# A change to a kernel

A Trainium2 kernel in raw Bass. Each change is traced through the code before it is run; then its result is given, and at the end why.

## The inputs

From the reference program:

~~~python
D_MODEL = 1024
BATCH = 1
SEQ = 512
DEPTH = 2
N_MIXERS = 2
HEAD_DIM_A = 64
DIL_GROUPS = ((128, 1), (512, 4), (2048, 16))
HEADS_PER_GROUP_A = 6
N_HEADS_A = HEADS_PER_GROUP_A * len(DIL_GROUPS)
WIDTH_A = N_HEADS_A * HEAD_DIM_A
N_BUCKETS = 32
T5_MAX_DISTANCE = 1024
N_HEADS_B = 16
QK_NOPE_DIM = 64
QK_ROPE_DIM = 32
V_HEAD_DIM = 64
Q_LORA_RANK = 256
KV_LORA_RANK = 128
WIDTH_B = N_HEADS_B * V_HEAD_DIM
IN_B = Q_LORA_RANK + KV_LORA_RANK + QK_ROPE_DIM + WIDTH_B
ROPE_THETA = 10000.0
Q_BLOCK = 128
DEPTH_A = (DEPTH + N_MIXERS - 1) // N_MIXERS
DEPTH_B = DEPTH // N_MIXERS
DEEPNORM_ALPHA = (2.0 * DEPTH) ** 0.25
DEEPNORM_BETA = (8.0 * DEPTH) ** -0.25
LN_EPS = 1e-5
RMS_EPS = 1e-6
NEG_INF = -1e30
N_META = 16
D_RNN = D_MODEL
LRU_HEADS = 16
LRU_HEAD_DIM = D_RNN // LRU_HEADS
CONV_A = 4
LRU_C = 8.0
D_CONV = D_MODEL
CONV_B = 3
N_GROUPS = 4
EXPERTS_PER_GROUP = 8
N_EXPERTS = N_GROUPS * EXPERTS_PER_GROUP
TOP_K = 2
D_EXPERT = D_MODEL // 2
BLK = 128
def setup_inputs(seed=0):
    out = dict(first_inputs(seed))
    for name, value in second_inputs(seed + 1).items():
        if name != "x":
            out[name + "_2"] = value
    return out
def setup_inputs(seed=0):
    import zlib
    import numpy as np
    out = dict(_drawn_inputs(seed))
    spreads = {}
    factors = {'c': 2.848,
     'rel_bias': 8.0,
     'ada_b': 8.0,
     'a_w_in': 4.845,
     'a_w_out': 6.33,
     'b_w_in': 2.958,
     'b_q_norm': 8.0,
     'b_w_uq': 8.0,
     'b_kv_norm': 8.0,
     'b_w_out': 2.967,
     'lru_conv_b_2': 3.353,
     'lru_b_a_2': 41.419,
     'lru_b_i_2': 21.352,
     'moe_b_group_2': 5.532,
     'moe_b_expert_2': 17.858}
    for name, (base, spread) in spreads.items():
        noise = np.random.default_rng([zlib.crc32(name.encode()), seed]).standard_normal(out[name].shape)
        drawn = base * np.exp(spread * noise) if base else spread * noise
        out[name] = __import__('jax').numpy.asarray(drawn.astype(out[name].dtype))
    for name, factor in factors.items():
        out[name] = (out[name] * factor).astype(out[name].dtype)
    return out
~~~

## The kernel

This version passes the check below. Parts that the changes do not touch are left out, as marked.

~~~python
from contextlib import ExitStack
import numpy as np
import concourse.bass as bass
from concourse import mybir
F32 = mybir.dt.float32
BF16 = mybir.dt.bfloat16
I32 = mybir.dt.int32
U32 = mybir.dt.uint32
ALU = mybir.AluOpType
ACT = mybir.ActivationFunctionType
AX = mybir.AxisListType
P = 128
D = 1024
DC = D // P
S = 512
NT = S // P
# ... lines 17 to 28 left out
HB = 16
QL, KVL, ROPE = 256, 128, 32
NOPE = 64
QW = NOPE + ROPE
SCALE_B = float(QW) ** -0.5
NE = 32
# ... lines 35 to 38 left out
CAP = 128
NOVER = 8
NBLK = NE + NOVER
EMPTY = 1 << 20
# ... lines 43 to 53 left out
def constants():
# ... lines 55 to 57 left out
        step = dil // 4 if g == 2 else 1
# ... lines 59 to 71 left out
    rot = np.stack([np.concatenate([cos, cos]), np.concatenate([-sin, sin])], axis=1).astype(np.float32)
# ... lines 73 to 89 left out
TURN = {k: n for n, k in enumerate(STREAM)}
# ... lines 91 to 97 left out
SC0 = P
def with_router(out, l, order):
# ... lines 100 to 106 stand in the diff
    for u in range(36):
        j += FILL_A.get(u, [])
    for g in range(3):
        j += [f"negmax{g}", f"den{g}"]
# ... lines 111 to 118 stand in the diff
        j += [f"uy_{c}", f"ux_{c}"] + ([f"ra_{c - 1}", f"ri_{c - 1}"] if c else [])
    j += ["ra_7", "ri_7"]
# ... lines 121 to 135 left out
JOBS = plan_jobs()
JOB = {n: i for i, n in enumerate(JOBS)}
assert len(JOB) == len(JOBS)
UNITS_A = [(0, h, n) for h in range(HPG) for n in range(NT)] + [(g, h, None) for g in (1, 2) for h in range(HPG)]
NUA = len(UNITS_A)
NUB = HB * NT
def build(nc, a, out):
    with ExitStack() as ctx:
        def sb(name, shape, dt=F32):
            return ctx.enter_context(nc.sbuf_tensor(name, shape, dt))
        def sem(name):
            return ctx.enter_context(nc.semaphore(name))
        ring = sb("ring", [P, SLABS * SLAB])
        arena = sb("arena", [P, 24576])
# ... lines 150 to 153 left out
        before = sb("before", [P, P], BF16)
# ... lines 155 to 157 left out
        mod = sb("mod", [P, 2, 24])
        lamc = sb("lamc", [P, 4, DC])
        half_b = sb("half_b", [P, 2, DC])
        spec = sb("spec", [P, 64])
        expert_of = arena[:, 24528:24560]
        group_of = sb("group_of", [P, NE])
        negm = sb("negm", [P, GROUPS, NT, HPG])
# ... lines 165 to 172 stand in the diff
        over_i = sb("over_i", [1, 16], I32)
        gates = sb("gates", [P, 2, 5])
        ps = ctx.enter_context(nc.psum_tensor("ps", [P, 8, 512], F32))
        def at(o, n):
            return arena[:, o:o + n]
        X = at(0, 5 * D).rearrange("p (t d) -> p t d", d=D)
        HT = at(5120, DC * TM).rearrange("p (c t) -> p c t", t=TM)
        R0 = 9344
# ... lines 181 to 187 left out
        q_g = [at(qkv_at[g % 2], GC * S).rearrange("p (c t) -> p c t", t=S) for g in range(GROUPS)]
        k_g = [at(qkv_at[g % 2] + 1536, GC * S).rearrange("p (c t) -> p c t", t=S) for g in range(GROUPS)]
        v_g = [at(qkv_at[g % 2] + 3072, NT * GW).rearrange("p (t f) -> p t f", f=GW) for g in range(GROUPS)]
        sg_a = at(qkv_at[1], 9 * S).rearrange("p (c t) -> p c t", t=S)
        rows_m = at(R0 + 9216, 3 * S).rearrange("p (g t) -> p g t", t=S)
        rows_d = at(R0 + 10752, 3 * S).rearrange("p (g t) -> p g t", t=S)
        rows_t = at(R0 + 12288, S)
# ... lines 195 to 205 stand in the diff
        pT_b = [at(4096, 512), at(R0 + 14592, 512)]
        oT_b = HT[:, :, META:TM]
# ... lines 208 to 229 left out
        RT = R0 + 13136
        elm = at(RT, 5 * NE).rearrange("p (t n) -> p t n", n=NE)
        oh1 = at(RT + 160, 5 * NE).rearrange("p (t n) -> p t n", n=NE)
        oh2 = at(RT + 320, 5 * NE).rearrange("p (t n) -> p t n", n=NE)
        adr = at(RT + 480, 5 * NE).rearrange("p (t n) -> p t n", n=NE)
        tq = at(RT + 640, 5 * NE).rearrange("p (t n) -> p t n", n=NE)
        ohb = at(RT + 800, 80).bitcast(BF16).rearrange("p (t n) -> p t n", n=NE)
        g8 = at(RT + 880, 40).rearrange("p (t n) -> p t n", n=8)
        e8 = at(RT + 920, 40).rearrange("p (t n) -> p t n", n=8)
        gi8 = at(RT + 960, 40).bitcast(U32).rearrange("p (t n) -> p t n", n=8)
# ... lines 240 to 246 stand in the diff
        brow = at(R0 + 256, 1536).rearrange("p (g i) -> p g i", g=3)
        bsel = at(R0 + 1792, 1536).rearrange("p (g i) -> p g i", g=3)
        relb = at(R0 + 3328, 18)
        hsel = lnp[0:HPG, 0, 0:GC * P].rearrange("p (c f) -> p c f", f=P)
        meta_x = X[:, 4, :]
        def dram(name, shape, dt=F32):
            return nc.dram_tensor(name, shape, dt, kind="Internal").ap()
        bvec = dram("bias_vectors", [HPG, 3, 512])
# ... lines 255 to 266 stand in the diff
        vec_own, act_own = sem("vec_own"), sem("act_own")
# ... lines 268 to 273 left out
        scores_ready, scores_read = sem("scores_ready"), sem("scores_read")
        max_ready, probs_ready = sem("max_ready"), sem("probs_ready")
        pt_ready, pt_copied, pv_done, o_copied = (sem(n) for n in ("pt_ready", "pt_copied", "pv_done", "o_copied"))
# ... lines 277 to 280 left out
        qr_ready, kr_ready, head_ready, vB_ready = (sem(n) for n in ("qr_ready", "kr_ready", "head_ready", "vB_ready"))
# ... lines 282 to 285 left out
        u_copied, r_tanh, s_ready, i_tanh, root_ready = (sem(n) for n in ("u_copied", "r_tanh", "s_ready", "i_tanh", "root_ready"))
# ... lines 287 to 295 stand in the diff
            sem(n) for n in ("gate_ready", "up_ready", "tanh_ready", "hb_ready", "y_ready", "yo_ready"))
# ... lines 297 to 311 left out
        def rows_of(tile):
            return META if tile == 4 else P
# ... lines 314 to 318 left out
        def taken(eng, name):
            eng.wait_ge(proj_free[JOB[name] % 2], JOB[name] // 2 + 1)
# ... lines 321 to 325 left out
        def done(eng, name):
            eng.wait_ge(proj_done, JOB[name] + 1)
# ... lines 328 to 331 left out
        def spread(ap, at_dim, n):
            dims = [list(x) for x in ap.ap]
            return bass.AP(ap.tensor, ap.offset, dims[:at_dim] + [[0, n]] + dims[at_dim:])
# ... lines 335 to 347 left out
        def consumed(turn):
# ... lines 349 to 352 left out
            last = {
                "ada": lambda: f"mod{l}_{s}",
# ... lines 355 to 361 stand in the diff
                "sc_in": lambda: f"{('bg', 'cg', 'cv')[s[0]]}_{3 + 4 * s[1]}",
                "sc_out": lambda: "outD_3",
            }[kind]()
            return proj_done, JOB[last] + 1
        def source(kind, l, s):
# ... lines 367 to 376 left out
            if kind == "win_b":
                lo = (0, 416, 928)[s]
# ... lines 379 to 403 left out
        def _(sp):
# ... lines 405 to 409 left out
            def experts(l):
                base = TURN[("expert", l, (0, 0))]
                for pair in (0, None):
                    if pair == 0:
                        for r in range(6):
                            sp.wait_ge(*consumed(base + r - SLABS))
                            sp.dma_start(expert_slab(base + r, r % 3), expert_source(l, r // 3, r % 3))\
                              .then_inc(slab_landed[(base + r) % SLABS], 16)
                    else:
                        with sp.Fori(1, NE // 2) as i:
                            for r in range(6):
                                used = (gate_ready, up_ready, y_ready)[r % 3]
                                sp.wait_ge(used, NE * l + i * 2 + (r // 3 - 1))
                                sp.dma_start(expert_slab(base + r, r % 3), expert_source(l, i * 2 + r // 3, r % 3))\
                                  .then_inc(slab_landed[(base + r) % SLABS], 16)
# ... lines 425 to 428 left out
                for j in range(NOVER):
                    with sp.If(n_over > j):
# ... lines 431 to 433 left out
                        for w in range(3):
                            sp.dma_start(expert_slab(base + w, w), expert_source(l, e, w)).then_inc(o["w"], 16)
# ... lines 436 to 449 left out
        def _(pe):
            count = [0]
            def begin(name):
                n = count[0]
                assert JOBS[n] == name, (JOBS[n], name)
                if n >= 2:
                    pe.wait_ge(proj_free[n % 2], n // 2)
                return ps[:, 2 * (n % 2), :], ps[:, 2 * (n % 2) + 1, :]
            def end(ins):
                ins.then_inc(proj_done, 1)
                count[0] += 1
            def product(dst, pairs):
                for i, (w, m) in enumerate(pairs):
                    ins = pe.matmul(dst, w, m, start=i == 0, stop=i == len(pairs) - 1)
                return ins
# ... lines 465 to 490 left out
            def router(l):
                def tile(t):
# ... lines 493 to 496 left out
                    b0, _ = begin(f"router{l}_{t}")
                    end(product(b0[0:rows_of(t), 0:36], [(HT[:, k, tokens(t)], rw[:, l, k, :]) for k in range(DC)]))
                return tile
            def feature_major(name, w, cols_, moving, m=P, n=DC):
                b0, b1 = begin(name)
# ... lines 502 to 508 left out
            def token_major(name, tile, y, parts):
                b0, b1 = begin(name)
# ... lines 511 to 514 left out
            def modulation(l, s):
                acc = slab(TURN[("ada", l, s)])[:, 0:512]
                pe.wait_ge(mod_sum, 6 * l + s + 1)
                b0, _ = begin(f"mod{l}_{s}")
# ... lines 519 to 521 left out
            def gate_rows(l):
                pe.wait_ge(diag_ready, l + 1)
                b0, b1 = begin(f"gateb{l}")
# ... lines 525 to 528 left out
            b0, _ = begin("params")
            end(pe.transpose(b0[:, 0:NROWS], prow[0:NROWS, :], ident[0:NROWS, 0:NROWS]))
            b0, _ = begin("taps")
# ... lines 532 to 535 left out
            for g in range(3):
                b0, _ = begin(f"toep{g}")
# ... lines 538 to 543 left out
            def qkv(g, i):
# ... lines 545 to 553 left out
                else:
                    n = i - 6
                    b0, _ = begin(f"qkv{g}_{i}")
# ... lines 557 to 564 left out
            def scores_a(u):
# ... lines 566 to 572 left out
                lo, c = 64 * (h % 2), h // 2
# ... lines 574 to 581 left out
                ins.then_inc(scores_ready, 1)
            def width_a(u):
                g, _, n = UNITS_A[u]
# ... lines 585 to 629 left out
            pe.wait_ge(probs_ready, NUA)
            for g in range(3):
                for name, src in (("negmax", negm), ("den", den)):
                    b0, _ = begin(f"{name}{g}")
# ... lines 634 to 637 left out
            for c in range(9):
                b0, _ = begin(f"fac_{c}")
# ... lines 640 to 646 left out
            pe.wait_ge(pt_copied, NUA)
# ... lines 648 to 656 left out
            b0, _ = begin("rms0")
            end(product(b0, [(ones[:], sgB[:, 0, :]), (ones[:], sgB[:, 1, :])]))
            b0, _ = begin("rms1")
# ... lines 660 to 665 left out
            wv = wkv.rearrange("p (h x f) -> p h x f", h=HB, x=2)
            wq = shaped(tq_, 2, HB * QW)
            pe.wait_ge(lat_ready, 3)
            for t in range(NT):
                b0, b1 = begin(f"vB_{t}")
# ... lines 671 to 714 stand in the diff
                U = NUA + u
                pe.wait_ge(pt_copied, U + 1)
                pair = h // 2 + 9
                if h % 2 == 0 and t == 0:
                    pe.wait_ge(o_copied, pair - 1)
# ... lines 720 to 734 stand in the diff
                    pv_b(u - 3)
            pe.wait_ge(pt_copied, NUA + NUB)
# ... lines 737 to 745 left out
            def lru_gates(c):
                pe.wait_ge(bd_in[c % 2], 16 * 4 * (c // 2 + 1))
                pe.wait_ge(xc_ready, c + 1)
                for i, name in enumerate(("ra", "ri")):
                    b0, b1 = begin(f"{name}_{c}")
# ... lines 751 to 765 left out
            out_and_turn(3, 2, (4, 0, 1, 2, 3), lambda t: token_major(f"outC_{t}", t, lambda k: yT[:, k, tokens(t)],
                                                                      [(shaped(turns[k // 4], 4, D), k % 4) for k in range(DC)]),
                         router(0))
            def route(l):
                tiles = range(5 if l == 0 else 4)
                pe.wait_ge(onehot_ready, l + 1)
                b0, _ = begin(f"ranks{l}")
# ... lines 773 to 778 stand in the diff
                for c in range(DC):
                    ins = pe.transpose(ps[:, c // 4, P * (c % 4):P * (c % 4 + 1)], xe[par][:, P * c:P * (c + 1)], ident[:])
                ins.then_inc(xe_used, 1)
            def up_down(w, src, dst):
                for f in range(FC):
                    ins = product(dst[:, P * f:P * (f + 1)], [(w[:, k, P * f:P * (f + 1)], src[:, k, :]) for k in range(DC)])
# ... lines 785 to 808 left out
            def over_blocks(l):
                o, base = ov[l], TURN[("expert", l, (0, 0))]
                pe.wait_ge(route_ready, l + 1)
                n_over = pe.value_load(over_i[0:1, 8:9], min_val=0, max_val=NOVER)
                for j in range(NOVER):
                    with pe.If(n_over > j):
# ... lines 815 to 820 left out
                        up_down(expert_slab(base, 0), xeT[0], ps[:, 2, :]).then_inc(o["g"], 1)
                        up_down(expert_slab(base + 1, 1), xeT[0], ps[:, 3, :]).then_inc(o["g"], 1)
                        pe.wait_ge(o["h"], j + 1)
                        down(expert_slab(base + 2, 2), 0).then_inc(o["y"], 1)
# ... lines 825 to 827 left out
            def experts(l):
                base = TURN[("expert", l, (0, 0))]
                pe.wait_ge(proj_free[0], (count[0] + 1) // 2)
                pe.wait_ge(proj_free[1], count[0] // 2)
# ... lines 832 to 874 left out
        def job_bank(name, n=512):
            return ps[:, bank(name), 0:n]
# ... lines 877 to 885 left out
        def _(act):
            own = [0]
            def mark(ins):
                own[0] += 1
                ins.then_inc(act_own, 1)
            def settle():
                act.wait_ge(act_own, own[0])
            def free(ins, name):
                ins.then_inc(proj_free[JOB[name] % 2], 1)
# ... lines 895 to 898 left out
            act.dma_start(relb[0:NB, :], a["rel_bias"]).then_inc(consts_in, 16)
# ... lines 900 to 940 left out
            def qkv_out(g, i):
# ... lines 942 to 945 left out
                if i < 6:
                    dst = (q_g if i < 3 else k_g)[g][:, i % 3, :]
                    src = job_bank(name)
                    if g:
                        dst, src = tiles4(dst), by_residue(src)
# ... lines 951 to 953 left out
            def silu_tanh(name, dst, n=512):
                done(act, name)
                act.activation(dst, job_bank(name, n), ACT.Tanh, scale=0.5).then_inc(silu_ready, 1)
            def pt_copy(U, pT):
# ... lines 958 to 961 left out
                act.activation(pT[U % 2][:, 0:w], ps[:, (6, 1)[U % 2], 0:w], ACT.Copy).then_inc(pt_copied, 1)
# ... lines 963 to 991 left out
            act.activation(at(R0 + 9216, 3 * S)[0:HPG, :], at(R0 + 9216, 3 * S)[0:HPG, :], ACT.Exp).then_inc(fac_exp, 1)
            normed_and_turned(1, 0, range(NT))
            for c in range(3):
# ... lines 995 to 1002 stand in the diff
            act.wait_ge(x1_out, 64)
            for t in range(NT):
                done(act, f"vB_{t}")
# ... lines 1006 to 1019 stand in the diff
                    act.wait_ge(max_ready, U + 1)
# ... lines 1021 to 1028 stand in the diff
            normed_and_turned(2, 1, range(NT))
            def lru_decay(c):
                if c >= 2:
                    act.wait_ge(yT_ready, c - 1)
                for name, dst, hbias in ((f"ra_{c}", sT, 0), (f"ri_{c}", gx, 1)):
                    done(act, name)
# ... lines 1035 to 1056 left out
            def xet_copy(E, par, first=False):
# ... lines 1058 to 1060 left out
                act.activation(xeT[par], ps[:, 0:2, :].rearrange("p a (b c) -> p (a b) c", c=P), ACT.Copy).then_inc(xet_copied, 1)
            def expert(l, e, par, with_next=True):
# ... lines 1063 to 1073 left out
                act.activation(halves(yo[par]), ps[:, 6:8, :], ACT.Copy).then_inc(yo_ready, 1)
            def experts(l):
# ... lines 1076 to 1086 left out
                for j in range(NOVER):
                    with act.If(n_over > j):
                        act.wait_ge(o["xt"], j + 1)
                        act.activation(xeT[0], ps[:, 0:2, :].rearrange("p a (b c) -> p (a b) c", c=P), ACT.Copy).then_inc(o["xc"], 1)
# ... lines 1091 to 1097 left out
                        act.activation(halves(yo[0]), ps[:, 6:8, :], ACT.Copy).then_inc(o["yo"], 1)
                    with act.Else():
                        act.nop()
            def route(l):
                act.wait_ge(pg_in, l + 1)
                mark(act.activation(adr[:, :, 0:NG], adr[:, :, 0:NG], ACT.Exp))
                act.activation(sm[:, 5, :], sm[:, 4, :], ACT.Exp).then_inc(pg_exp, 1)
# ... lines 1105 to 1118 left out
        def _(vec):
            own = [0]
            def mark(ins):
                own[0] += 1
                ins.then_inc(vec_own, 1)
            def settle():
                vec.wait_ge(vec_own, own[0])
            def step(ins):
                mark(ins)
                settle()
            def free(ins, name):
                ins.then_inc(proj_free[JOB[name] % 2], 1)
# ... lines 1131 to 1257 left out
            def o_copy_a(pair):
                vec.wait_ge(pv_done, O_LAST[pair] + 1)
                g = pair // 3
                src, dst = ps[:, (7, 3)[pair % 2], :], oT_a[:, pair, :]
                if g:
                    src, dst = tiles4(src), by_residue(dst)
# ... lines 1264 to 1297 left out
            vec.tensor_tensor(m_, spread(t_, 1, 3), m_, ALU.subtract).then_inc(fac_in, 1)
# ... lines 1299 to 1303 left out
            vec.tensor_tensor(m_, m_, spread(s_, 1, 3), ALU.mult).then_inc(factors_ready, 1)
# ... lines 1305 to 1352 left out
            SWAP = [(i + 16) % 32 for i in range(32)]
# ... lines 1354 to 1360 left out
            vec.tensor_tensor(krB[0:32, :], tmpB[0][0:32, :], tmpB[1][0:32, :], ALU.add).then_inc(kr_ready, 1)
            vec.wait_ge(kr_ready, 1)
            for i, width in enumerate((QL, KVL)):
                done(vec, f"rms{i}")
                free(vec.tensor_scalar(tmpB[i], job_bank(f"rms{i}"), 1.0 / width, RMS_EPS, ALU.mult, ALU.add), f"rms{i}")
            gate_copy(1)
            vec.wait_ge(rms_sd, 2)
            for i in range(2):
                mark(vec.reciprocal(tmpB[i], tmpB[i]))
            settle()
# ... lines 1371 to 1390 stand in the diff
                vec.tensor_scalar(nmax[:, 4 + U % 4:5 + U % 4], nmax[:, U % 4:U % 4 + 1], SCALE_B, None, ALU.mult).then_inc(max_ready, 1)
# ... lines 1392 to 1395 left out
            def o_copy_b(pair):
# ... lines 1397 to 1407 stand in the diff
            vec.wait_ge(x1_back, 16)
# ... lines 1409 to 1411 left out
            settle()
# ... lines 1413 to 1445 left out
            def route(l):
                tiles = range(5 if l == 0 else 4)
# ... lines 1448 to 1469 left out
                vec.tensor_tensor(sm[:, 4, :], e8[:, :, 1], e8[:, :, 0], ALU.subtract).then_inc(pg_in, 1)
# ... lines 1471 to 1480 left out
                vec.tensor_tensor(ohb[:, 0:4, :], oh1[:, 0:4, :], oh2[:, 0:4, :], ALU.add).then_inc(onehot_ready, 1)
                vec.wait_ge(pg_exp, l + 1)
# ... lines 1483 to 1488 left out
                b = job_bank(name)
                nt = 5 if l == 0 else 4
                c = b[:, 0:NE * nt].rearrange("p (t n) -> p t n", n=NE)
                A, T_ = adr[:, 0:nt, :], tq[:, 0:nt, :]
                mark(vec.tensor_copy(cnt[:, 0, :], b[:, 160:192]))
                mark(vec.tensor_copy(load_i, b[0:1, 160:192]))
# ... lines 1495 to 1502 stand in the diff
                step(vec.tensor_tensor_scan(cnt[:, 2, :], cnt[:, 1, :], cnt[:, 3, :], 0.0, ALU.add, ALU.add))
                step(vec.tensor_tensor(cnt[:, 0, :], cnt[:, 2, :], cnt[:, 1, :], ALU.subtract))
# ... lines 1505 to 1525 stand in the diff
                vec.wait_ge(tanh_ready, E + 1)
# ... lines 1527 to 1555 left out
            def alpha(l):
                vec.wait_ge(h_out, 16 * (5 if l == 0 else 9))
                for t in range(5 if l == 0 else 4):
                    r = rows_of(t)
                    vec.tensor_scalar(X[0:r, t, :], X[0:r, t, :], ALPHA, None, ALU.mult).then_inc(alpha_done, 1)
# ... lines 1561 to 1594 left out
        def _(pool):
            own = [0]
            def mark(ins):
                own[0] += 1
                ins.then_inc(pool_own, 1)
            def settle():
                pool.wait_ge(pool_own, own[0])
# ... lines 1602 to 1604 left out
            settle()
            pool.affine_select(out=ident[:], in_=ident[:], compare_op=ALU.not_equal, fill=1.0, base=0,
                               pattern=[[-1, P]], channel_multiplier=1).then_inc(pool_set, 1)
            pool.memset(ones_h[:], 1.0).then_inc(pool_set, 1)
            pool.affine_select(out=before[:], in_=before[:], compare_op=ALU.is_gt, fill=0.0, base=0,
                               pattern=[[1, P]], channel_multiplier=-1).then_inc(pool_set, 1)
# ... lines 1611 to 1623 stand in the diff
            pool.wait_ge(bvec_out, 16)
            pool.dma_start(bias0, bass.AP(bvec.tensor, 0, [[1, P], [1536, HPG], [1, 384]])).then_inc(toep_in, 16)
            for g in (1, 2):
                pool.dma_start(bias12[g - 1], bass.AP(bvec.tensor, 512 * g + P, [[1, P], [1536, HPG], [1, P]])).then_inc(toep_in, 16)
            LNP = [(a["ln_g"][0], a["ln_b"][0]), (a["ln_g"][1], a["ln_b"][1])] + [
                (a["ln_g_2"][l, i], a["ln_b_2"][l, i]) for l in range(2) for i in range(2)]
            def load_lnp(l):
                for i in range(2):
                    v = LNP[l][i]
                    pool.dma_start(lnp[:, i, :], bass.AP(v.tensor, v.offset, [[0, P], [1, D]])).then_inc(lnp_in, 16)
# ... lines 1634 to 1647 left out
            pool.wait_ge(pv_done, NUA)
            pool.dma_start(X[:, 0:NT, :], a["x"][0].rearrange("(t p) d -> p t d", p=P)).then_inc(x_back, 16)
            pool.wait_ge(factors_ready, 1)
            pool.wait_ge(lnp_in, 32)
            for t in range(NT):
                affine(0, t)
                pool.dma_start(x1_d[P * t:P * (t + 1), :], X[:, t, :]).then_inc(x1_out, 16)
            pool.dma_start(rot, a["rotary"]).then_inc(rot_in, 16)
            load_lnp(1)
            pool.wait_ge(pv_done, NUA + NUB)
            pool.wait_ge(x1_out, 64)
            pool.dma_start(X[:, 0:NT, :], x1_d.rearrange("(t p) d -> p t d", p=P)).then_inc(x1_back, 16)
# ... lines 1660 to 1673 left out
                affine(1, t)
            load_lnp(2)
# ... lines 1676 to 1681 stand in the diff
                vg, ve = a["moe_b_group_2"][l], a["moe_b_expert_2"][l]
                pool.dma_start(rb[:, l, 0:NG], bass.AP(vg.tensor, vg.offset, [[0, P], [1, NG]])).then_inc(rw_in, 16)
                pool.dma_start(rb[:, l, NG:36], bass.AP(ve.tensor, ve.offset, [[0, P], [1, NE]])).then_inc(rw_in, 16)
            def rows_out(l, t):
                r0 = P * t
                pool.dma_start(h_d[l][r0:r0 + rows_of(t), :], X[0:rows_of(t), t, :]).then_inc(h_out, 16)
# ... lines 1688 to 1693 left out
            def gather(l, e):
# ... lines 1695 to 1697 left out
                def rows(n):
                    pool.indirect_dma_start(out=xe[e % 2][0:n], out_offset=None, in_=h_d[l],
                                            in_offset=bass.IndirectOffsetOnAxis(ap=slot_tok[0:n, e:e + 1], axis=0),
                                            bounds_check=(TM if l == 0 else S) - 1, oob_is_err=False).then_inc(xe_landed[e % 2], 16)
                by_load(e, rows)
            def scatter(l, e):
                pool.wait_ge(yo_ready, NE * l + e + 1)
                def rows(n):
                    pool.indirect_dma_start(out=ya_d[l], out_offset=bass.IndirectOffsetOnAxis(ap=slot_ids[0:n, e:e + 1], axis=0),
                                            in_=yo[e % 2][0:n], in_offset=None, bounds_check=2 * (TM if l == 0 else S) - 1,
                                            oob_is_err=False).then_inc(yo_sent[e % 2], 16)
# ... lines 1709 to 1723 stand in the diff
                gather(l, 0)
# ... lines 1725 to 1733 left out
                for j in range(NOVER):
                    with pool.If(n_over > j):
                        b = NE + j
                        pool.indirect_dma_start(out=xe[0], out_offset=None, in_=h_d[l],
                                                in_offset=bass.IndirectOffsetOnAxis(ap=slot_tok[:, b:b + 1], axis=0),
                                                bounds_check=(TM if l == 0 else S) - 1, oob_is_err=False).then_inc(o["x"], 16)
# ... lines 1740 to 1746 left out
            def combined(l, order):
# ... lines 1748 to 1752 left out
                for t in order:
                    affine(3 + 2 * l, t)
                    if l == 1:
                        pool.dma_start(out[0, P * t:P * (t + 1), :], X[:, t, :]).then_inc(out_sent, 16)
# ... lines 1757 to 1794 left out
~~~

## The check

Each version is built for the chip and then run in the instruction-level simulator with its race detector on. The run must end, and the outputs must be finite and agree with the reference within bounds. A version can fail by a data race, a semaphore race, a deadlock, NaN or inf, wrong values, a read of memory that it has not written, or a refusal by the build. The simulator fills memory that was never written with NaN and refuses most reads of bytes that still belong to an earlier tile. The race detector takes semaphore waits and drains, with what follows from them, as order. Queue order serves between TensorE's matmuls and transposes, except in the row-tile case below; on another engine it does not order a compute instruction's write after an earlier compute instruction's read, whatever the distance. It also counts as data races, when nothing orders them, two engines on one PSUM bank and 32-partition quadrant, reads included; two matmuls from different row tiles of one tiling mode into one bank and quadrant; and two Pool instructions in which different Q7 cores both read or both write the same 16 partitions, the cores being counted from each operand's start partition. A wait on an engine's compute instruction covers its earlier compute instructions. Most reads of SBUF or PSUM bytes last written under another tensor's name are refused, padding included.

## Change 1, to the kernel above

~~~diff
--- before.py
+++ after.py
@@ -100,7 +100,7 @@
     j = []
     for i, t in enumerate(order):
         j += [f"{out}_{t}"] + ([f"router{l}_{order[i - 2]}"] if i > 1 else [])
-    return j + [f"router{l}_{t}" for t in order[-2:]] + [f"ranks{l}"]
+    return j + [f"router{l}_{t}" for t in order[-2:]] + [f"ranks{l}", f"table{l}"]
 def plan_jobs():
     j = ["params", "taps", "mod0_0"] + [f"toep{g}" for g in range(3)] + [f"mod0_{s}" for s in range(1, 6)]
     j += [f"qkv0_{i}" for i in range(10)]
@@ -111,8 +111,8 @@
     j += [f"fac_{c}" for c in range(9)]
     j += [f"outA_{t}" for t in range(NT)]
     j += [f"lat_{c}" for c in range(4)] + ["rms0", "rms1"] + ["gateb1"] + [f"vB_{t}" for t in range(NT)]
-    j += [f"qr_{i}" for i in range(4)] + [f"sgB_{c}" for c in range(DC)] + ["qn_0", "kn_0", "qn_1", "kn_1"]
-    for h in range(2, 8):
+    j += [f"sgB_{c}" for c in range(DC)]
+    for h in range(HB):
         j += [f"qn_{h}", f"kn_{h}"]
     j += [f"outB_{t}" for t in range(NT)]
     for c in range(DC):
@@ -165,8 +165,6 @@
         den = sb("den", [P, GROUPS, NT, HPG])
         nmax = sb("nmax", [P, 8])
         dsum = sb("dsum", [P, 8])
-        slots_i = sb("slots_i", [P, 10], I32)
-        assign_id = sb("assign_id", [P, 10], I32)
         slot_ids = arena[:, 24448:24488].bitcast(I32)
         slot_tok = arena[:, 24488:24528].bitcast(I32)
         load_i = mod[0:1].rearrange("p l n -> p (l n)")[:, 0:NE].bitcast(I32)
@@ -195,11 +193,11 @@
         rows_s = at(R0 + 12800, S)
         vB = at(0, NT * D).rearrange("p (t f) -> p t f", f=D)
         sgB = at(R0, DC * S).rearrange("p (c t) -> p c t", t=S)
-        qrB = at(R0 + 4096, 4 * S).rearrange("p (c t) -> p c t", t=S)
+        qB = [at(R0 + 4096 + 512 * i, S) for i in range(4)]
+        kB = [at(R0 + 8192 + 512 * i, S) for i in range(4)]
+        q_swap = at(R0 + 10240, S)
         krB = at(R0 + 6144, S)
         latB = at(R0 + 6656, 3 * S).rearrange("p (c t) -> p c t", t=S)
-        qnB = [at(R0 + 8192 + 512 * i, S) for i in range(3)]
-        knB = [at(R0 + 9728 + 512 * i, S) for i in range(3)]
         rot = at(R0 + 11264, 2 * S).rearrange("p (c t) -> p c t", t=S)
         tmpB = [at(R0 + 12288, S), at(R0 + 12800, S)]
         sp_b = sp_a
@@ -240,7 +238,15 @@
         ei8 = at(RT + 1000, 40).bitcast(U32).rearrange("p (t n) -> p t n", n=8)
         sm = at(RT + 1040, 80).rearrange("p (n t) -> p n t", t=5)
         cnt = at(RT + 1120, 4 * NE).rearrange("p (n e) -> p n e", e=NE)
-        slf = at(RT + 1248, 10).rearrange("p (t k) -> p t k", k=2)
+        row_of = at(R0 + 8192, 10).rearrange("p (t k) -> p t k", k=2)
+        block_of = at(R0 + 8208, 10).rearrange("p (t k) -> p t k", k=2)
+        picked = at(R0 + 8224, 2 * 5 * NE).rearrange("p (k t n) -> p k t n", k=2, n=NE)
+        blk = at(R0 + 8544, 5 * NE).rearrange("p (t n) -> p t n", n=NE)
+        emptied = at(R0 + 8704, NBLK)
+        row_hot = at(R0 + 8960, 10 * CAP).rearrange("p (i r) -> p i r", r=CAP)
+        block_hot = at(R0 + 10240, 10 * NBLK).rearrange("p (i b) -> p i b", b=NBLK)
+        column_no = at(R0 + 10656, CAP)
+        assign_no = at(R0 + 10784, 10)
         ovf = at(RT + 1258, 16)
         prow = at(R0, P)
         prow2 = at(R0 + 128, P)
@@ -255,12 +261,11 @@
         x1_d = dram("x1_rows", [S, D])
         h_d = [dram(f"h_rows{l}", [(TM, S)[l], D]) for l in range(2)]
         ya_d = [dram(f"assignment_rows{l}", [2 * (TM, S)[l], D]) for l in range(2)]
-        tab_d = [dram(f"slot_table{l}", [P * NBLK, 1], I32) for l in range(2)]
         slab_landed = [sem(f"slab_landed{i}") for i in range(SLABS)]
         proj_done = sem("proj_done")
         proj_free = [sem(f"proj_free{i}") for i in range(2)]
         prow_set, prow_in = sem("prow_set"), sem("prow_in")
-        consts_in, table_in = sem("consts_in"), sem("table_in")
+        consts_in, numbers_set, hot_ready = sem("consts_in"), sem("numbers_set"), sem("hot_ready")
         rot_in, gates_ready = sem("rot_in"), sem("gates_ready")
         x_in, meta_in, x_back, x1_out, x1_back = (sem(n) for n in ("x_in", "meta_in", "x_back", "x1_out", "x1_back"))
         pool_own, pool_set = sem("pool_own"), sem("pool_set")
@@ -287,9 +292,7 @@
         lam_a, lam_b = sem("lam_a"), sem("lam_b")
         cg_copied = sem("cg_copied")
         rw_in, h_out = sem("rw_in"), sem("h_out")
-        pg_in, pg_exp, onehot_ready, slots_ready, ids_out, ids_in, tok_ready = (
-            sem(n) for n in ("pg_in", "pg_exp", "onehot_ready", "slots_ready", "ids_out", "ids_in", "tok_ready"))
-        table_out = sem("table_out")
+        pg_in, pg_exp, onehot_ready, tok_ready = (sem(n) for n in ("pg_in", "pg_exp", "onehot_ready", "tok_ready"))
         xe_landed = [sem(f"xe_landed{i}") for i in range(2)]
         xe_used, xet_ready, xet_copied = sem("xe_used"), sem("xet_ready"), sem("xet_copied")
         gate_ready, up_ready, tanh_ready, hb_ready, y_ready, yo_ready = (
@@ -355,7 +358,7 @@
                 "win_a": lambda: f"qkv{s[1]}_{(2, 5, 9)[s[0]]}" if s[0] < 3 else f"sgA_{3 * s[1] + 2}",
                 "wout_a": lambda: "outA_3",
                 "win_b": lambda: ("lat_3", "sgB_3", "sgB_7")[s],
-                "ukv": lambda: "kn_7", "uq": lambda: "kn_7",
+                "ukv": lambda: "kn_15", "uq": lambda: "kn_15",
                 "wout_b": lambda: "outB_3",
                 "lru_in": lambda: f"{'ux' if s > 1 else 'uy'}_{3 + 4 * (s % 2)}",
                 "lru_out": lambda: "outC_3",
@@ -671,44 +674,28 @@
                 for h, b in enumerate((b0, b1)):
                     ins = pe.matmul(b, latB[:, 2, P * t:P * (t + 1)], wv[:, 8 * h:8 * h + 8, 1, :], start=True, stop=True)
                 end(ins)
-            for i in range(4):
-                b0, _ = begin(f"qr_{i}")
-                for r in range(4):
-                    o = QW * (4 * i + r) + NOPE
-                    ins = product(b0[32 * r:32 * r + 32, :], [(wq[:, k, o:o + ROPE], latB[:, k, :]) for k in range(2)])
-                end(ins)
             for c in range(DC):
                 turn = TURN[("win_b", 0, 1 + c // 4)]
                 landed(pe, turn)
                 feature_major(f"sgB_{c}", shaped(turn, DC, 512), slice(P * (c % 4), P * (c % 4 + 1)), WHOLE)
-            def qn_kn(hp):
-                b0, _ = begin(f"qn_{hp}")
-                for r in range(2):
-                    o = QW * (2 * hp + r)
-                    ins = product(b0[64 * r:64 * r + 64, :], [(wq[:, k, o:o + NOPE], latB[:, k, :]) for k in range(2)])
-                end(ins)
-                b0, _ = begin(f"kn_{hp}")
-                for r in range(2):
-                    ins = product(b0[64 * r:64 * r + 64, :], [(wv[:, 2 * hp + r, 0, :], latB[:, 2, :])])
-                end(ins)
+            def qn_kn(h):
+                b0, _ = begin(f"qn_{h}")
+                end(product(b0[0:QW, :], [(wq[:, k, QW * h:QW * (h + 1)], latB[:, k, :]) for k in range(2)]))
+                b0, _ = begin(f"kn_{h}")
+                end(product(b0[0:NOPE, :], [(wv[:, h, 0, :], latB[:, 2, :])]))
             def scores_b(u):
                 h, t = u // NT, u % NT
                 U = NUA + u
                 if t == 0:
                     if h == 0:
-                        pe.wait_ge(qr_ready, 4)
-                        pe.wait_ge(kr_ready, 4)
+                        pe.wait_ge(kr_ready, 5)
                         taken(pe, "vB_2")
                         taken(pe, "vB_3")
-                    if h % 2 == 0:
-                        taken(pe, f"qn_{h // 2}")
-                        taken(pe, f"kn_{h // 2}")
+                    pe.wait_ge(qr_ready, h + 1)
+                    taken(pe, f"kn_{h}")
                 pe.wait_ge(scores_read, U - 1)
                 b = ps[:, 4 + U % 2, :]
-                lo, hp, r = 64 * (h % 2), (h // 2) % 3, 32 * (h % 4)
-                tt = slice(P * t, P * (t + 1))
-                pe.matmul(b, qnB[hp][lo:lo + 64, tt], knB[hp][lo:lo + 64, :], start=True, stop=False)
-                pe.matmul(b, qrB[r:r + 32, h // 4, tt], krB[r:r + 32, :], start=False, stop=True)\
+                pe.matmul(b, qB[h % 4][0:QW, P * t:P * (t + 1)], kB[h % 4][0:QW, :], start=True, stop=True)\
                   .then_inc(scores_ready, 1)
             def pv_b(u):
                 h, t = u // NT, u % NT
@@ -720,15 +707,15 @@
                 o = ps[64 * (h % 2):64 * (h % 2) + 64, (7, 3)[pair % 2], :]
                 product(o[:, P * t:P * (t + 1)], [(vB[:, k, HD * h:HD * (h + 1)], pT_b[U % 2][:, P * k:P * (k + 1)]) for k in range(NT)])\
                     .then_inc(pv_done, 1)
-            qn_kn(0)
-            qn_kn(1)
-            pe.wait_ge(proj_free[0], (JOB["kn_1"] + 2) // 2)
-            pe.wait_ge(proj_free[1], (JOB["kn_1"] + 1) // 2)
+            for h in range(3):
+                qn_kn(h)
+            pe.wait_ge(proj_free[0], (JOB["kn_2"] + 2) // 2)
+            pe.wait_ge(proj_free[1], (JOB["kn_2"] + 1) // 2)
             for u in range(NUB + 3):
                 if u < NUB:
                     scores_b(u)
-                if u % 8 == 4 and u // 8 + 2 < 8:
-                    qn_kn(u // 8 + 2)
+                if u % 4 == 2 and u // 4 + 3 < HB:
+                    qn_kn(u // 4 + 3)
                 if 2 <= u < NUB + 2:
                     turn_probs(NUA + u - 2, sp_b, 512)
                 if u >= 3:
@@ -773,6 +760,13 @@
                 for t in tiles:
                     product(b0[:, NE * t:NE * (t + 1)], [(before[:], ohb[:, t, :])] + [(ones_h[:], ohb[:, s, :]) for s in range(t)])
                 end(product(b0[:, 160:192], [(ones_h[:], ohb[:, s, :]) for s in tiles]))
+                b0, _ = begin(f"table{l}")
+                n = 2 * len(tiles)
+                for i in range(n):
+                    r = rows_of(i // 2)
+                    pe.wait_ge(hot_ready, (0, 10)[l] + i + 1)
+                    ins = pe.matmul(b0[:, 0:NBLK], row_hot[0:r, i, :], block_hot[0:r, i, :], start=i == 0, stop=i == n - 1)
+                end(ins)
             def turn_slots(E, par):
                 pe.wait_ge(xe_landed[par], (E - par) * 8 + 16)
                 pe.wait_ge(xet_copied, E)
@@ -995,8 +989,8 @@
                 done(act, f"lat_{c}")
                 act.activation(sgB[:, c, :], job_bank(f"lat_{c}"), ACT.Square).then_inc(lat_sq, 1)
             act.wait_ge(kr_ready, 1)
-            for r in range(1, 4):
-                act.activation(krB[32 * r:32 * r + 32, :], krB[0:32, :], ACT.Copy).then_inc(kr_ready, 1)
+            for i in range(4):
+                act.activation(kB[i][NOPE:QW, :], krB[0:ROPE, :], ACT.Copy).then_inc(kr_ready, 1)
             for i in range(2):
                 taken(act, f"rms{i}")
                 act.activation(tmpB[i], tmpB[i], ACT.Sqrt).then_inc(rms_sd, 1)
@@ -1006,14 +1000,14 @@
                 free(act.activation(halves(vB[:, t, :]), job_pair(f"vB_{t}"), ACT.Copy), f"vB_{t}")
             for c in range(DC):
                 silu_tanh(f"sgB_{c}", sgB[:, c, :])
-            def qn_kn_out(hp):
-                for name, dst in ((f"qn_{hp}", qnB[hp % 3]), (f"kn_{hp}", knB[hp % 3])):
+            def qn_kn_out(h):
+                for name, dst, n in ((f"qn_{h}", qB[h % 4], QW), (f"kn_{h}", kB[h % 4], NOPE)):
                     done(act, name)
-                    if hp >= 3:
-                        act.wait_ge(scores_ready, NUA + 8 * (hp - 2))
-                    free(act.activation(dst, job_bank(name), ACT.Copy), name)
-            qn_kn_out(0)
-            qn_kn_out(1)
+                    if h >= 4:
+                        act.wait_ge(scores_ready, NUA + NT * (h - 3))
+                    free(act.activation(dst[0:n, :], job_bank(name)[0:n, :], ACT.Copy), name)
+            for h in range(3):
+                qn_kn_out(h)
             for u in range(NUB + 2):
                 if u < NUB:
                     U = NUA + u
@@ -1021,8 +1015,8 @@
                     act.wait_ge(pt_ready, U - 2)
                     act.activation(sp_b[U % 3], ps[:, 4 + U % 2, :], ACT.Exp, bias=nmax[:, 4 + U % 4:5 + U % 4],
                                    scale=SCALE_B, accum_out=dsum[:, U % 4:U % 4 + 1]).then_inc(scores_read, 1)
-                if u % 8 == 4 and u // 8 + 2 < 8:
-                    qn_kn_out(u // 8 + 2)
+                if u % 4 == 2 and u // 4 + 3 < HB:
+                    qn_kn_out(u // 4 + 3)
                 if u >= 2:
                     pt_copy(NUA + u - 2, pT_b)
             turn_copy(2, 4)
@@ -1371,20 +1365,18 @@
             for c, (gain, i) in enumerate(((col("qn", 0), 0), (col("qn", 1), 0), (col("kvn"), 1))):
                 vec.scalar_tensor_tensor(latB[:, c, :], latB[:, c, :], gain, tmpB[i], ALU.mult, ALU.mult).then_inc(lat_ready, 1)
             vec.wait_ge(lat_ready, 3)
-            for i in range(4):
-                name = f"qr_{i}"
-                done(vec, name)
-                mark(vec.stream_shuffle(tmpB[1], job_bank(name), SWAP))
-                free(vec.tensor_tensor(tmpB[0], job_bank(name), rot[:, 0, :], ALU.mult), name)
-                taken(vec, name)
-                settle()
-                step(vec.tensor_tensor(tmpB[1], tmpB[1], rot[:, 1, :], ALU.mult))
-                vec.tensor_tensor(qrB[:, i, :], tmpB[0], tmpB[1], ALU.add).then_inc(qr_ready, 1)
-                vec.wait_ge(qr_ready, i + 1)
             for c in range(DC):
                 silu_times(f"sgB_{c}", sgB[:, c, :], 9 + c)
             taken(vec, "sgB_6")
             taken(vec, "sgB_7")
+            def rotate_q(h):
+                q, other = qB[h % 4][NOPE:QW, :], q_swap[NOPE:QW, :]
+                taken(vec, f"qn_{h}")
+                step(vec.stream_shuffle(other, q, SWAP))
+                mark(vec.tensor_tensor(q, q, rot[NOPE:QW, 0, :], ALU.mult))
+                step(vec.tensor_tensor(other, other, rot[NOPE:QW, 1, :], ALU.mult))
+                vec.tensor_tensor(q, q, other, ALU.add).then_inc(qr_ready, 1)
+                vec.wait_ge(qr_ready, h + 1)
             def scores_max_b(U):
                 vec.wait_ge(scores_ready, U + 1)
                 step(vec.tensor_reduce(nmax[:, U % 4:U % 4 + 1], ps[:, 4 + U % 2, :], AX.X, ALU.max, negate=True))
@@ -1397,11 +1389,15 @@
                 vec.wait_ge(pv_done, O_LAST[pair] + 1)
                 vec.scalar_tensor_tensor(oT_b[:, pair - 9, :], ps[:, (7, 3)[pair % 2], :], 0.5, sgB[:, pair - 9, :],
                                          ALU.mult, ALU.mult).then_inc(o_copied, 1)
+            for h in range(3):
+                rotate_q(h)
             for u in range(NUB + 1):
                 if u < NUB:
                     scores_max_b(NUA + u)
                 if u >= 1:
                     probs_b(NUA + u - 1)
+                if u % 4 == 3 and u // 4 + 3 < HB:
+                    rotate_q(u // 4 + 3)
                 if u >= 12 and (u - 12) % 8 == 0 and (u - 12) // 8 < 7:
                     o_copy_b(9 + (u - 12) // 8)
             o_copy_b(16)
@@ -1495,8 +1491,9 @@
                 step(vec.tensor_scalar(T_, c, float(CAP), None, ALU.is_ge))
                 for k in range(2, 5):
                     step(vec.scalar_tensor_tensor(T_, c, float(CAP * k), T_, ALU.is_ge, ALU.add))
-                step(vec.scalar_tensor_tensor(A, c, float(NBLK), spread(expert_of[:], 1, nt), ALU.mult, ALU.add))
-                step(vec.scalar_tensor_tensor(A, T_, 1.0 - CAP * NBLK, A, ALU.mult, ALU.add))
+                B = blk[:, 0:nt, :]
+                mark(vec.scalar_tensor_tensor(A, T_, float(-CAP), c, ALU.mult, ALU.add))
+                mark(vec.tensor_tensor(B, T_, spread(expert_of[:], 1, nt), ALU.add))
                 step(vec.tensor_scalar(cnt[:, 1, :], cnt[:, 0, :], float(CAP), None, ALU.is_gt))
                 for k in range(2, 5):
                     step(vec.scalar_tensor_tensor(cnt[:, 1, :], cnt[:, 0, :], float(CAP * k), cnt[:, 1, :], ALU.is_gt, ALU.add))
@@ -1505,21 +1502,32 @@
                 step(vec.scalar_tensor_tensor(cnt[:, 0, :], cnt[:, 0, :], float(NE - 1), expert_of[:], ALU.add, ALU.subtract))
                 free(vec.scalar_tensor_tensor(T_, c, float(CAP), spread(cnt[:, 0, :], 1, nt), ALU.is_ge, ALU.mult), name)
                 taken(vec, name)
-                step(vec.tensor_tensor(A, A, T_, ALU.add))
+                step(vec.tensor_tensor(B, B, T_, ALU.add))
                 for k, oh in enumerate((oh1, oh2)):
-                    mark(vec.tensor_tensor(oh[:, 0:nt, :], oh[:, 0:nt, :], A, ALU.mult))
+                    mark(vec.tensor_tensor(picked[:, k, 0:nt, :], oh[:, 0:nt, :], A, ALU.mult))
+                    mark(vec.tensor_tensor(oh[:, 0:nt, :], oh[:, 0:nt, :], B, ALU.mult))
                 settle()
                 for k, oh in enumerate((oh1, oh2)):
-                    mark(vec.tensor_reduce(slf[:, 0:nt, k], oh[:, 0:nt, :], AX.X, ALU.add))
+                    mark(vec.tensor_reduce(row_of[:, 0:nt, k], picked[:, k, 0:nt, :], AX.X, ALU.add))
+                    mark(vec.tensor_reduce(block_of[:, 0:nt, k], oh[:, 0:nt, :], AX.X, ALU.add))
                 settle()
-                vec.tensor_copy(slots_i[:, 0:2 * nt], slf[:, 0:nt, :].rearrange("p t k -> p (t k)")).then_inc(slots_ready, 1)
+                vec.wait_ge(numbers_set, 2)
+                for i in range(2 * nt):
+                    t, k = i // 2, i % 2
+                    mark(vec.tensor_scalar(row_hot[:, i, :], column_no, row_of[:, t, k:k + 1], None, ALU.is_equal))
+                    vec.tensor_scalar(block_hot[:, i, :], column_no[:, 0:NBLK], block_of[:, t, k:k + 1], assign_no[:, i:i + 1],
+                                      ALU.is_equal, ALU.mult).then_inc(hot_ready, 1)
                 ovt = at(RT + 480, NOVER * NE)[0:1, :].rearrange("p (j e) -> p j e", e=NE)
                 step(vec.tensor_tensor(ovt, spread(cnt[0:1, 2, :], 1, NOVER), spread(expert_of[0:1, 0:NOVER], 2, NE), ALU.is_le))
                 mark(vec.tensor_copy(ovf[0:1, 8:9], cnt[0:1, 2, NE - 1:NE]))
                 step(vec.tensor_reduce(ovf[0:1, 0:8], ovt, AX.X, ALU.add))
                 step(vec.tensor_scalar(ovf[0:1, 0:8], ovf[0:1, 0:8], float(NE - 1), None, ALU.min))
                 vec.tensor_copy(over_i[0:1, 0:9], ovf[0:1, 0:9]).then_inc(route_ready, 1)
-                vec.wait_ge(ids_in, 16 * (l + 1))
+                name = f"table{l}"
+                done(vec, name)
+                step(vec.tensor_scalar(emptied, job_bank(name, NBLK), 0.0, float(EMPTY), ALU.is_equal, ALU.mult))
+                free(vec.scalar_tensor_tensor(slot_ids[:], job_bank(name, NBLK), -1.0, emptied, ALU.add, ALU.add), name)
+                taken(vec, name)
                 vec.tensor_scalar(slot_tok[:], slot_ids[:], 1, None, ALU.arith_shift_right).then_inc(tok_ready, 1)
             def expert(l, e, par):
                 E = NE * l + e
@@ -1611,13 +1619,9 @@
             pool.wait_ge(pool_set, 3)
             pool.memset(relb[NB:NB + 1, :], NEG).then_inc(prow_set, 1)
             pool.wait_ge(prow_set, 1)
-            mark(pool.memset(slot_ids, EMPTY))
             mark(pool.iota(expert_of[:], pattern=[[1, NE]], base=0, channel_multiplier=0, allow_small_or_imprecise_dtypes=True))
             mark(pool.iota(group_of[:], pattern=[[1, NG], [0, EPG]], base=0, channel_multiplier=0, allow_small_or_imprecise_dtypes=True))
-            mark(pool.iota(assign_id[:], pattern=[[2 * P, 5], [1, 2]], base=0, channel_multiplier=2))
             settle()
-            for l in range(2):
-                pool.dma_start(tab_d[l].rearrange("(p b) o -> p (b o)", b=NBLK), slot_ids).then_inc(table_in, 16)
             taken(pool, "toep1")
             taken(pool, "toep2")
             pool.dma_start(bvec, brow[0:HPG, :, :]).then_inc(bvec_out, 16)
@@ -1676,6 +1680,10 @@
             for c in range(2, DC):
                 load_bd(c)
             pool.wait_ge(yT_ready, DC)
+            pool.iota(column_no, pattern=[[1, CAP]], base=0, channel_multiplier=0, allow_small_or_imprecise_dtypes=True)\
+                .then_inc(numbers_set, 1)
+            pool.iota(assign_no, pattern=[[2 * P, 5], [1, 2]], base=1, channel_multiplier=2, allow_small_or_imprecise_dtypes=True)\
+                .then_inc(numbers_set, 1)
             for l in range(2):
                 pool.dma_start(rw[:, l, :, 0:NG], a["moe_w_group_2"][l].rearrange("(c p) n -> p c n", p=P)).then_inc(rw_in, 16)
                 pool.dma_start(rw[:, l, :, NG:36], a["moe_w_expert_2"][l].rearrange("(c p) n -> p c n", p=P)).then_inc(rw_in, 16)
@@ -1709,15 +1717,6 @@
                 by_load(e, rows)
             def experts(l):
                 tiles = range(5 if l == 0 else 4)
-                pool.wait_ge(table_in, 32)
-                pool.wait_ge(slots_ready, l + 1)
-                for t in tiles:
-                    for k in range(2):
-                        r, i = rows_of(t), 2 * t + k
-                        pool.indirect_dma_start(out=tab_d[l], out_offset=bass.IndirectOffsetOnAxis(ap=slots_i[0:r, i:i + 1], axis=0),
-                                                in_=assign_id[0:r, i:i + 1], in_offset=None).then_inc(ids_out, 16)
-                pool.wait_ge(ids_out, 16 * (10 if l == 0 else 18))
-                pool.dma_start(slot_ids[:], tab_d[l].rearrange("(p b) o -> p (b o)", b=NBLK)).then_inc(ids_in, 16)
                 pool.wait_ge(tok_ready, l + 1)
                 pool.wait_ge(h_out, 16 * (5 if l == 0 else 9))
                 pool.wait_ge(route_ready, l + 1)
~~~

### Trace

1. Hunks in order.
   - `with_router` appends `table{l}`.
   - `plan_jobs` drops `qr_*` and lists `qn_h`, `kn_h` for 16 heads.
   - `slots_i` and `assign_id` go.
   - `qrB`, `qnB`, `knB` become `qB`, `kB`, `q_swap`.
   - `slf` goes; `row_of` up to `assign_no` are placed at R0+8192..10794.
   - `tab_d` and its semaphores go; `numbers_set` and `hot_ready` come.
   - The `ukv` and `uq` slabs are held until `kn_15`.
   - PE: per-head projections, one K=96 score matmul, a table matmul.
   - ACT: four copies of `krB` into `kB`, and a per-head `qn_kn_out`.
   - DVE: `rotate_q`, then one-hot routing and the slot ids from PSUM.
   - Pool: the table memset, DMAs and scatters go; two iotas come.

2. Job plan. The B list was 4 `qr` + 16 `qn`/`kn`, and is now 32, so 12 more and the same parity. `table0` shifts later jobs by one. Banks come from `n % 2` in `begin` and from `bank(name)` by job, and PE `experts` computes its waits from `count[0]`, which `end` of the table increments. The PE order `qn_0, kn_0, qn_1...` follows the list. No assert is broken.

3. Arena of phase B, relative to R0: `sgB` 0..4096, `qB` 4096..6144, `krB` 6144..6656, `latB` 6656..8192, `kB` 8192..10240, `q_swap` 10240..10752, `rot` 11264..12288. These are disjoint. The old `knB` reached 11264, so the loop's neighbours see no larger range. `rot` now has to live through the loop; the place of `sp_a` is left out, so overlap with it cannot be checked.

4. Is the early write of `kB[i][NOPE:QW, :]` safe? ACT does it after `kr_ready` 1, where the old `qnB` was first written after the sgB jobs. `rows_m` (9216..10752) is read by the fac jobs, and `sg_a` belongs to the attention A output. Both precede outA and lat in job order, and `kr_ready` follows the lat stage. Where the gateb1 diagonal lies is not printed. Of the printed names none is live there.

5. `kr_ready`: DVE gives 1, ACT gives 4, PE waits for 5. ACT's increments come only after its own wait for 1, so no wait is ambiguous. Later `kn` copies write `dst[0:64]` only, so rows 64..95 keep the rotated key for all 16 heads.

6. First heads. PE issues `qn_kn(0..2)`, ACT copies 96 and 64 rows, and DVE runs `rotate_q(0..2)`. `taken(vec, "qn_0")` follows ACT's free. The shuffle is stepped before `q` is rewritten, so the write after the read is ordered. `other` is stepped before the add, and `qr_ready` is waited before `q_swap` is reused. All operands start at partition 64, so no two-input op has inputs in different quadrants. The old ops used `rot` on all partitions, so rows 64..95 are filled.

7. The wait before the loop uses `(JOB["kn_2"] + 2) // 2` and `(JOB["kn_2"] + 1) // 2`. With N = JOB+1 jobs these are ceil(N/2) and floor(N/2), exactly the even and odd counts. In the loop `qn` and `kn` write only bank 0 or 2, while the transposes use 6/1 and PV uses 7/3.

8. Middle trips. At u=2 PE issues head 3, ACT copies it after exp 2, and DVE rotates it at u=3; scores need it at u=12. At u=6 head 4 goes into `qB[0]`, and ACT waits for `scores_ready` NUA+4, which is all of head 0. PE had waited for `qr_ready` before those scores, so DVE's in-place work is ordered too. At u=50 head 15 is projected, at u=51 it is rotated, at u=60 it is used. At u=54 the index would be 16 and is excluded.

9. Can it lock? DVE at u=3 waits for ACT at u=2, which waits for PE's `qn_kn(3)` after `scores_b(2)`, which needs `scores_read` U-1: exp 0 only. `begin("qn_4")` needs `qn_3` freed at ACT u=2. Every edge points back. Holding `ukv`/`uq` until `kn_15` blocks only later slabs; the sgB weights are used before head 0. The stream order is unseen, but `kn_7` also followed sgB.

10. Score arithmetic: columns QW*h..QW*h+96 of `wq` put nope in 0..63 and rope in 64..95, and `kB` holds the same order. K=96 equals the old 64+32 sum.

11. Routing values. `A = c - 128*T`, `B = T + e`, then `(NE-1-e+start)` where c >= 128: row and block as in the old `row*NBLK + block`. A and B are marked, and the next `step` covers both before T_ is overwritten. Only one input of each is PSUM. `assign_no` is 1+256t+k+2p = id+1. The table matmul puts row r on partition r and the block in the column, matching `(p b)`.

12. Empty slots give 0-1+2^20 = 1048575, shifted 524287; both exceed the gather and scatter bounds. `row_hot` has 128 columns, so all partitions of `slot_ids` are written, making up for the dropped memset.

13. `hot_ready`: layer 0 gives 10, layer 1 gives 8, and PE waits (0,10)[l]+i+1. The `row_hot` write precedes the `block_hot` increment, so that wait covers it. Layer 1 rewrites follow `done(vec, "table0")`.

14. Tile 4 uses K=16 in a bank whose other products use K=128. Is that a row-tile conflict? Both start at row 0 and are of different tiling modes, while the counted case is different row tiles of one mode. All write one bank with `start` only on i=0, which the Trainium skill's PSUM page gives as the correct accumulation flags. Rows 16..127 of tile 4 are not contracted, and DVE reduced the same `oh1` range before.

15. Space of the new routing buffers: 8202, 8218, 8544, 8704, 8744, then 8960..10240, ..10640, 10656..10784, 10794: disjoint. `ovt` covers `adr` and part of `tq`, both settled; `blk` lies apart. Pool writes `column_no` once, after `yT_ready` DC, and DVE waits for `numbers_set` 2. It must survive the layer 0 experts and the short convolution; their buffers and `yT` are left out. No printed line overwrites it.

16. Removed waits: `slots_ready`, `ids_out`, `ids_in`, `table_in`. Pool still waits for `tok_ready`, later than all of them. DVE's layer 1 `slot_ids` write follows the combined rows of layer 0, which need the scatters that read the ids.

17. Weighing: no printed line fails. The riskiest accesses are the long-lived `column_no` and the early `kB` rows; the first is closed by `numbers_set` only as far as layout is seen, the second by `act.wait_ge(kr_ready, 1)`. The forecast is a pass, with doubt resting on hidden aliases.

Verdict before the run: it passes the check (chance of passing: 73 in 100).

### Result

The version passed the check.

## Why change 1 passed

A near version failed with a data race:

~~~text
RaceCondition: Single-core race (core 0)
WRITE(arena) without proper synchronization with prior op WRITE(arena) which is Activation instruction #230, but this WRITE is only synchronized with Activation instructions through #227.
Prior Instruction I-7260 : ACT Activation wait:S[pt_ready]>=37 out=[dt.float32@arena_set+22400:[[24576, 128], [1, 512]], dt.float32@dsum_set+3:[[8, 128], [1, 1]]] in=[dt.float32@ps_set+2560:[[4096, 128], [1, 512]], dt.float32@nmax_set+7:[[8, 128], [1, 1]], 0.10206207261596575, 0] func=ActivationFunctionType.Exp  update:S[scores_read]++1
[cut]
~~~

From that version to this one:

~~~diff
--- before.py
+++ after.py
@@ -196,4 +196,5 @@
         qB = [at(R0 + 4096 + 512 * i, S) for i in range(4)]
         kB = [at(R0 + 8192 + 512 * i, S) for i in range(4)]
+        q_swap = at(R0 + 10240, S)
         krB = at(R0 + 6144, S)
         latB = at(R0 + 6656, 3 * S).rearrange("p (c t) -> p c t", t=S)
@@ -1370,5 +1371,5 @@
             taken(vec, "sgB_7")
             def rotate_q(h):
-                q, other = qB[h % 4][NOPE:QW, :], tmpB[1][NOPE:QW, :]
+                q, other = qB[h % 4][NOPE:QW, :], q_swap[NOPE:QW, :]
                 taken(vec, f"qn_{h}")
                 step(vec.stream_shuffle(other, q, SWAP))
~~~

The place most easily broken is the scratch for `rotate_q`, which now runs inside the attention loop beside ACT's `Exp`. With R0 = 9344, `q_swap = at(R0 + 10240, S)` is arena 19584..20096. That was exactly the old `knB[1]`, so it was loop storage before, and `kB` ends where it begins.

The near version used `tmpB[1]`, 22144..22656. Its message names an `Exp` writing 22400..22912: a shared 22400..22656. The wait `pt_ready>=37` and `nmax_set+7` give U = 39, so u = 3 and `sp_b[0]`. The other write is likely the shuffle of `rotate_q(3)`, the first one inside the loop. Its `taken(vec, "qn_3")` reaches only ACT's `qn_3` copy at u = 2; the `kn_3` copy, one `pt_copy` and then that `Exp` follow. This fits #227 against #230.

The rule is the checker's: two engines' writes to the same bytes need a semaphore path. DVE and ACT have none here, so disjoint bytes are what protects. In the starting kernel `tmpB[1]` served the `krB` rotation, the `rms1` factors and `qr_*`, all before DVE's loop; PE's `pe.wait_ge(qr_ready, 4)` held the B scores, hence every B `Exp`, behind it.

On a chip. No chip run of this version is shown, and a pass in the simulator leaves that open.

The trace in hindsight. The forecast was right. One detail of step 11 is false, without effect: of A and B only A has a PSUM input, since B adds `T_` and `expert_of`, both in SBUF. Step 3 placed `q_swap` clear of its neighbours and step 6 ordered its reuse, which closes the real risk only in part: the `Exp` outputs running beside it were never set against it, and step 17 ranked `column_no` and the `kB` rows as riskiest. Step 3 left the place of `sp_a` open; the message puts `sp_b[0]` at 22400, past `rot`, which ends at 21632. Steps 3, 4, 9, 15 and 16 rested partly on left-out lines; the pass settles those doubts for the simulator only.

To carry over. When a scratch computation moves from before a pipelined loop into it, compare the scratch's byte range with every buffer that other engines write in that loop, and check how far its last cross-engine wait really reaches.
